# Splitting of one output-projection weight unit moved from the Pool engine to ScalarE and VectorE, with Pool held back around it

A Trainium2 kernel in raw Bass, reviewed for correctness before it was run.

## The reference

~~~python
import math
import jax, jax.numpy as jnp
from jax import lax
import numpy as np
D_MODEL = 1024
BATCH = 1
SEQ = 1024
DEPTH = 1
N_MEM = 256
D_FF = 2816
D_POOL = 512
POOL_WINDOWS = (2, 4, 8, 16)
N_POOL_GROUPS = len(POOL_WINDOWS)
POOL_GROUP = D_POOL // N_POOL_GROUPS
D_SSM = 256
SSM_GROUP = 16
N_SSM_GROUPS = D_SSM // SSM_GROUP
SSM_STATE = 64
N_XHEADS = 4
XHEAD_DIM = D_MODEL // N_XHEADS
D_IN = D_POOL + D_SSM + 2 * D_MODEL
EPS = 1e-6
kernel_name = "hybrid_pool_s5_gated_encoder_layer"
def _rms_norm(v, g):
    vf = v.astype(jnp.float32)
    r = lax.rsqrt(jnp.mean(vf * vf, axis=-1, keepdims=True) + EPS)
    return (vf * r).astype(v.dtype) * g
def _swiglu(u, w_gate, w_up, w_down):
    return (jax.nn.silu(u @ w_gate) * (u @ w_up)) @ w_down
def _centred_pool_minus_self(v, window):
    L = v.shape[1]
    left = window // 2
    right = window - 1 - left
    c = jnp.concatenate([jnp.zeros_like(v[:, :1]), jnp.cumsum(v, axis=1)], axis=1)
    t = jnp.arange(L)
    lo = jnp.clip(t - left, 0, L)
    hi = jnp.clip(t + right + 1, 0, L)
    s = jnp.take(c, hi, axis=1) - jnp.take(c, lo, axis=1)
    cnt = (hi - lo).astype(jnp.float32)[None, :, None]
    return s / cnt - v
def _pool_mixer(p, pool_w, pool_scale):
    B_, L, _ = p.shape
    pf = p.astype(jnp.float32)
    groups = [
        _centred_pool_minus_self(pf[..., g * POOL_GROUP:(g + 1) * POOL_GROUP], w)
        for g, w in enumerate(POOL_WINDOWS)
    ]
    pooled = jnp.stack(groups, axis=2).astype(p.dtype)
    mixed = jnp.einsum('blgc,gcd->blgd', pooled, pool_w)
    return mixed.reshape(B_, L, D_POOL) * pool_scale
def _complex_linear_combine(e1, e2):
    a1r, a1i, b1r, b1i = e1
    a2r, a2i, b2r, b2i = e2
    ar = a2r * a1r - a2i * a1i
    ai = a2r * a1i + a2i * a1r
    br = a2r * b1r - a2i * b1i + b2r
    bi = a2r * b1i + a2i * b1r + b2i
    return (ar, ai, br, bi)
def _s5_bidirectional(s, a_re, a_im, log_dt, b_re, b_im, c_re, c_im, d_skip):
    B_, L, _ = s.shape
    uf = s.astype(jnp.float32).reshape(B_, L, N_SSM_GROUPS, SSM_GROUP)
    y = uf * d_skip.astype(jnp.float32).reshape(N_SSM_GROUPS, SSM_GROUP)
    for direction in range(2):
        ar = a_re[direction].astype(jnp.float32)
        ai = a_im[direction].astype(jnp.float32)
        dt = jnp.exp(log_dt[direction].astype(jnp.float32))[:, None]
        mag = jnp.exp(dt * ar)
        ang = dt * ai
        abr = mag * jnp.cos(ang)
        abi = mag * jnp.sin(ang)
        den = ar * ar + ai * ai
        nr = abr - 1.0
        qr = (nr * ar + abi * ai) / den
        qi = (abi * ar - nr * ai) / den
        br = b_re[direction].astype(jnp.float32)
        bi = b_im[direction].astype(jnp.float32)
        bbr = qr[..., None] * br - qi[..., None] * bi
        bbi = qr[..., None] * bi + qi[..., None] * br
        bur = jnp.einsum('gph,blgh->blgp', bbr, uf)
        bui = jnp.einsum('gph,blgh->blgp', bbi, uf)
        a_r = jnp.broadcast_to(abr, bur.shape)
        a_i = jnp.broadcast_to(abi, bur.shape)
        _, _, xr, xi = lax.associative_scan(
            _complex_linear_combine, (a_r, a_i, bur, bui), axis=1, reverse=(direction == 1))
        cr = c_re[direction].astype(jnp.float32)
        ci = c_im[direction].astype(jnp.float32)
        y = y + jnp.einsum('ghp,blgp->blgh', cr, xr) - jnp.einsum('ghp,blgp->blgh', ci, xi)
    return y.reshape(B_, L, D_SSM).astype(s.dtype)
def _cross_attention(u, mem_n, w_q, w_kv, w_xo):
    B_, L, _ = u.shape
    M = mem_n.shape[1]
    q = (u @ w_q).reshape(B_, L, N_XHEADS, XHEAD_DIM)
    kv = mem_n @ w_kv
    k = kv[..., :D_MODEL].reshape(B_, M, N_XHEADS, XHEAD_DIM)
    v = kv[..., D_MODEL:].reshape(B_, M, N_XHEADS, XHEAD_DIM)
    scores = jnp.einsum('blhd,bmhd->bhlm', q.astype(jnp.float32), k.astype(jnp.float32)) / math.sqrt(XHEAD_DIM)
    probs = jax.nn.softmax(scores, axis=-1).astype(u.dtype)
    o = jnp.einsum('bhlm,bmhd->blhd', probs, v).reshape(B_, L, D_MODEL)
    return o @ w_xo
def setup_inputs(seed: int = 0) -> dict:
    key = jax.random.key(seed)
    ks = iter(jax.random.split(key, 48))
    f32 = jnp.float32
    def nrm(shape, scale):
        return jax.random.normal(next(ks), shape, f32) * scale
    def gain(shape):
        return 1.0 + 0.02 * jax.random.normal(next(ks), shape, f32)
    L_ = DEPTH
    G, P, H = N_SSM_GROUPS, SSM_STATE, SSM_GROUP
    inp = {}
    inp['x'] = jax.random.normal(next(ks), (BATCH, SEQ, D_MODEL), f32)
    inp['mem'] = jax.random.normal(next(ks), (BATCH, N_MEM, D_MODEL), f32)
    inp['ffn1_norm'] = gain((L_, D_MODEL))
    inp['ffn1_w_gate'] = nrm((L_, D_MODEL, D_FF), D_MODEL ** -0.5)
    inp['ffn1_w_up'] = nrm((L_, D_MODEL, D_FF), D_MODEL ** -0.5)
    inp['ffn1_w_down'] = nrm((L_, D_FF, D_MODEL), D_FF ** -0.5)
    inp['mix_norm'] = gain((L_, D_MODEL))
    inp['w_in'] = nrm((L_, D_MODEL, D_IN), D_MODEL ** -0.5)
    inp['pool_w'] = nrm((L_, N_POOL_GROUPS, POOL_GROUP, POOL_GROUP), POOL_GROUP ** -0.5)
    inp['pool_scale'] = gain((L_, D_POOL))
    inp['w_pool_proj'] = nrm((L_, D_POOL, D_MODEL), D_POOL ** -0.5)
    a_re = -0.5 + 0.01 * jax.random.normal(next(ks), (L_, 2, G, P), f32)
    a_im = math.pi * jnp.arange(P, dtype=f32) + 0.01 * jax.random.normal(next(ks), (L_, 2, G, P), f32)
    inp['ssm_a_re'] = a_re
    inp['ssm_a_im'] = a_im
    inp['ssm_log_dt'] = jax.random.uniform(next(ks), (L_, 2, G), f32, math.log(1e-3), math.log(1e-1))
    inp['ssm_b_re'] = nrm((L_, 2, G, P, H), (2.0 * H) ** -0.5)
    inp['ssm_b_im'] = nrm((L_, 2, G, P, H), (2.0 * H) ** -0.5)
    inp['ssm_c_re'] = nrm((L_, 2, G, H, P), (2.0 * P) ** -0.5)
    inp['ssm_c_im'] = nrm((L_, 2, G, H, P), (2.0 * P) ** -0.5)
    inp['ssm_d'] = nrm((L_, D_SSM), 1.0)
    inp['w_glu_val'] = nrm((L_, D_SSM, D_MODEL), D_SSM ** -0.5)
    inp['w_glu_gate'] = nrm((L_, D_SSM, D_MODEL), D_SSM ** -0.5)
    inp['w_mix_out'] = nrm((L_, D_MODEL, D_MODEL), D_MODEL ** -0.5)
    inp['xattn_norm'] = gain((L_, D_MODEL))
    inp['mem_norm'] = gain((L_, D_MODEL))
    inp['w_q'] = nrm((L_, D_MODEL, D_MODEL), D_MODEL ** -0.5)
    inp['w_kv'] = nrm((L_, D_MODEL, 2 * D_MODEL), D_MODEL ** -0.5)
    inp['w_xo'] = nrm((L_, D_MODEL, D_MODEL), D_MODEL ** -0.5)
    inp['ffn2_norm'] = gain((L_, D_MODEL))
    inp['ffn2_w_gate'] = nrm((L_, D_MODEL, D_FF), D_MODEL ** -0.5)
    inp['ffn2_w_up'] = nrm((L_, D_MODEL, D_FF), D_MODEL ** -0.5)
    inp['ffn2_w_down'] = nrm((L_, D_FF, D_MODEL), D_FF ** -0.5)
    inp['final_norm'] = gain((D_MODEL,))
    return inp
def reference(x, mem, ffn1_norm, ffn1_w_gate, ffn1_w_up, ffn1_w_down,
              mix_norm, w_in, pool_w, pool_scale, w_pool_proj,
              ssm_a_re, ssm_a_im, ssm_log_dt, ssm_b_re, ssm_b_im, ssm_c_re, ssm_c_im, ssm_d,
              w_glu_val, w_glu_gate, w_mix_out,
              xattn_norm, mem_norm, w_q, w_kv, w_xo,
              ffn2_norm, ffn2_w_gate, ffn2_w_up, ffn2_w_down, final_norm):
    h = x
    for l in range(DEPTH):
        h = h + 0.5 * _swiglu(_rms_norm(h, ffn1_norm[l]), ffn1_w_gate[l], ffn1_w_up[l], ffn1_w_down[l])
        u = _rms_norm(h, mix_norm[l])
        proj = u @ w_in[l]
        p = proj[..., :D_POOL]
        s = proj[..., D_POOL:D_POOL + D_SSM]
        g_pool = proj[..., D_POOL + D_SSM:D_POOL + D_SSM + D_MODEL]
        g_ssm = proj[..., D_POOL + D_SSM + D_MODEL:]
        z_pool = _pool_mixer(p, pool_w[l], pool_scale[l]) @ w_pool_proj[l]
        y_ssm = jax.nn.gelu(_s5_bidirectional(s, ssm_a_re[l], ssm_a_im[l], ssm_log_dt[l],
                                              ssm_b_re[l], ssm_b_im[l], ssm_c_re[l], ssm_c_im[l], ssm_d[l]))
        z_ssm = (y_ssm @ w_glu_val[l]) * jax.nn.sigmoid(y_ssm @ w_glu_gate[l])
        merged = jax.nn.sigmoid(g_pool) * z_pool + jax.nn.sigmoid(g_ssm) * z_ssm
        h = h + merged @ w_mix_out[l]
        h = h + _cross_attention(_rms_norm(h, xattn_norm[l]), _rms_norm(mem, mem_norm[l]),
                                 w_q[l], w_kv[l], w_xo[l])
        h = h + 0.5 * _swiglu(_rms_norm(h, ffn2_norm[l]), ffn2_w_gate[l], ffn2_w_up[l], ffn2_w_down[l])
    return _rms_norm(h, final_norm)
_drawn_inputs = setup_inputs
def setup_inputs(seed=0):
    import zlib
    import numpy as np
    out = dict(_drawn_inputs(seed))
    spreads = {}
    factors = {'ffn1_norm': 6.446,
     'mix_norm': 5.587,
     'pool_scale': 6.9,
     'ssm_a_re': 64.0,
     'ssm_a_im': 28.928,
     'ssm_log_dt': 29.72,
     'ssm_b_re': 40.832,
     'ssm_b_im': 40.928,
     'ssm_c_re': 40.584,
     'ssm_c_im': 39.968,
     'xattn_norm': 8.0,
     'mem_norm': 8.0,
     'ffn2_norm': 27.736,
     'final_norm': 8.438}
    for name, (base, spread) in spreads.items():
        noise = np.random.default_rng([zlib.crc32(name.encode()), seed]).standard_normal(out[name].shape)
        drawn = base * np.exp(spread * noise) if base else spread * noise
        out[name] = __import__('jax').numpy.asarray(drawn.astype(out[name].dtype))
    for name, factor in factors.items():
        out[name] = (out[name] * factor).astype(out[name].dtype)
    return out
~~~

## The kernel before

This version passed the check below.

Parts that the change does not touch are left out, as marked.

~~~python
import numpy as np
import concourse.bass as bass
from concourse import mybir
from contextlib import ExitStack
F32 = mybir.dt.float32
F32R = mybir.dt.float32r
ALU = mybir.AluOpType
ACT = mybir.ActivationFunctionType
AX = mybir.AxisListType.X
P = 128
D = 1024
L = 1024
KT = D // P
HALF = 512
F_FF = 2816
FT = F_FF // P
N_MEM = 256
HEADS = 4
HD = D // HEADS
WINDOWS = (2, 4, 8, 16)
PAD = max(WINDOWS) // 2
G = 16
HG = 16
S = 64
T = P // HG
NC = L // T
PAIRS = G // 2
COLS = 2 * PAIRS
DIAGS = 2 * T - 1
EPS = 1e-6
RING = 6
KV_BUFFER = (0, 1, 2, 3, 0, 1, 2, 3, 0, 1, 2, 4, 0, 1, 2, 4)
KP, FP, MP = KT // 2, FT // 2, KT // 2
EARLY_GATES = 2
LATE_GLU = 2
MERGED_SPLITS = ((0,), (1,), (2, 3), ())
INV_2PI = float(np.float32(1 / (2 * np.pi)))
ROUND = 1.5 * 2.0 ** 23
TWO_PI_HI = 6.28125
TWO_PI_LO = float(np.float32(2 * np.pi - 6.28125))
PI_IN = 3.1415925
GU_ORDER = ("w11", "w12", "s2", "s1", "w22", "s3", "s4")
GU_FIRST = ("s1", "s2", "s3", "w22", "w11", "w12", "s4")
GU_X = {"w11": ("b", 0), "w12": ("b", 1), "s4": ("b", 2), "s1": ("t", 0), "s3": ("t", 1), "w22": ("t", 2), "s2": ("t", 3)}
GU_N = 7 * FT
COPIES_FIRST, ADDS_FIRST, ADDS = 2, 9, 7
def combined_first(f, n):
    return f == 1 and n == 0
TURN_AT = ((5, 0), (5, 2), (5, 4), (5, 6), (7, 0), (7, 2), (7, 4), (7, 6))
KERN_AT = ((11, 0), (11, 1), (15, 0), (15, 1))
TURN_OUT = tuple((n + (i + 2) // 7, (i + 2) % 7) for n, i in TURN_AT)
DN = (((0,), 0, (((0, 1), 1), ((1, 1), 1)), 2),
      ((2, 3, 1), 1, (((1, 0), 1), ((1, 1), -1)), 0),
      ((2, 0, -1), 3, (((1, 1), 1),), 1),
# ... lines 55 to 58 left out
ACT_CHUNKS = ((0, 2), (2, 4), (4, 6), (6, 8), (8, 10))
DN_TARGETS = [sum(len(x[2]) for x in DN[:k]) for k in range(len(DN) + 1)]
DN_N = len(DN) * FP
DN_STEPS, DN_BANKS, DN_EVACS = len(DN) * (FP - 1), len(DN) * MP, DN_TARGETS[-1] * MP
LAST_STEPS, LAST_SUMS, LAST_SPREAD, LAST_ROOT = 4, 1, 3, 73
LAST_ODD, LAST_ODD_ADDS = (58, 59, 60, 62), (63, 64, 66)
LAST_EVEN, LAST_EVEN_ADDS = (67, 68), (71, 72)
POOL_SECOND, POOL_FIRST = (4, 5, 6, 7), (5, 7)
ODD_FIRST = (1, 3, 5, 7, 0, 2, 4, 6)
SUMS_AT, SPREAD_AT = (1, 3), (1, 6)
# ... lines 69 to 80 left out
RING_USES = [bank_ring(f) for f in range(2)]
BANK_AT = [{use: k for k, use in enumerate(uses)} for uses in RING_USES]
# ... lines 83 to 90 left out
class Pass:
    def __init__(self, kind, key, halves, raw):
        self.kind, self.key, self.halves, self.raw = kind, key, halves, raw
        self.landed, self.load_after, self.after, self.part = [], 0, [], 0
        self.high = self.sum = 0
        self.low = self.release = None
def stage_units():
    kv = [("v", k) for k in range(KT)] + [("k", m) for m in range(KT)]
    mix = [("w_in", 4), ("w_in", 5)] + [("w_in", m) for m in range(4)] + [("w_in", 6 + m) for m in range(KT)]
# ... lines 100 to 106 left out
def weight_plan():
# ... lines 108 to 110 left out
    at = units = unit_hi = high = sums = 0
    def take(kind, key, count, raw, low_by="pool"):
        nonlocal at
        at += at % count
        op = Pass(kind, key, [(at + k) % RING for k in range(count)], raw)
        at += count
        op.after = [holder[h].release for h in op.halves if holder[h]]
        for h in op.halves:
            holder[h] = op
        lows[low_by] += 1
        op.low = low_by, lows[low_by]
        ops.append(op)
        return op
    def arrive(raw, loads):
        after = sorted({x for r in raw for x in last_read[r] if x})
        for r in raw:
            landed[r] += 16 * loads
        return after, [(r, landed[r]) for r in raw]
    def arrive_part(r, part):
        landed[r + 4 * part] += 16
        return [last_read[r][part]], [(r + 4 * part, landed[r + 4 * part])]
    def unit():
        nonlocal units, unit_hi
        op = take("unit", units, 2, [units % 2])
        op.load_after, op.landed = arrive(op.raw, 1)
        units, unit_hi = units + 1, unit_hi + 1
        op.high, op.release = unit_hi, ("used", units)
        last_read[op.raw[0]] = [op.low, op.low]
    def ffn(f):
        nonlocal high, sums
        for n in range(FT):
            raw = [2 * ((n + 1 - f) % 2), 2 * ((n + 1 - f) % 2) + 1]
            after, where = arrive(raw, 1)
            order = GU_FIRST if combined_first(f, n) else GU_ORDER
            for i, name in enumerate(order):
                op = take("gu", (f, n, i, name), 1, raw)
                op.load_after, op.landed = after, where
                high += 1
                op.high, op.release = high, ("gstep", GU_N * f + 7 * n + i + 1)
                if name[0] == "s":
                    op.sum = sums + {"s1": 1, "s2": 2, "s3": 3, "s4": 5 if combined_first(f, n) else 4}[name]
            sums += 5 if combined_first(f, n) else 4
            for r in raw:
                last_read[r] = [op.low, op.low]
# ... lines 155 to 157 left out
                r = (first + (kp // 2 if s == 0 else (FP + 1) // 2 + (s - 1) * FP + kp)) % 4
                part = kp % 2 if s == 0 else 0
                after, where = arrive_part(r, part) if s == 0 else arrive([r], len(w[:2]))
                op = take("dn", (f, s, kp), 1, [r], "dve" if len(w) > 1 else "pool")
                op.load_after, op.landed, op.part = after, where, part
                high += 1
                op.high = high
                if len(w) > 1:
                    sums += 1
                    op.sum = sums
                op.release = (("dbank", DN_BANKS * f + MP * (s + 1)) if kp == FP - 1 else
                              ("dstep", DN_STEPS * f + (FP - 1) * s + kp + 1))
                if s == 0:
                    last_read[r][part] = op.low
                else:
                    last_read[r] = [op.low, op.low]
    _, rest = stage_units()
    ffn(0)
    for _ in rest:
        unit()
    ffn(1)
    return ops
def build(nc, a):
    ctx = ExitStack()
    with ctx:
        def sem(name):
            return ctx.enter_context(nc.semaphore(name))
        def tensors(where, specs):
            return [where.enter_context(nc.sbuf_tensor(n, s, d)) for n, s, d in specs]
        w_hi, w_lo, raw = tensors(ctx, [("w_hi", [P, RING, KP, P], F32R), ("w_lo", [P, RING, KP, P], F32R),
                                        ("raw", [P, 2, D], F32)])
        acc = tensors(ctx, [("acc", [P, L], F32)])[0]
        with ExitStack() as v:
            diag_hi, diag_lo = tensors(v, [("diag_hi", [P, L], F32R), ("diag_lo", [P, L], F32R)])
        sq, rn = tensors(ctx, [("sq", [P, L], F32), ("rn", [P, L], F32)])
        gains, ones, ident = tensors(ctx, [("gains", [P, 6, KT], F32), ("ones", [P, P], F32), ("ident", [P, P], F32)])
        ones_r, norm_hi, nidx, turn8 = tensors(ctx, [("ones_r", [P, P], F32R), ("norm_hi", [P, L // P], F32R),
                                                     ("nidx", [P, NC], F32), ("turn8", [P, COLS], F32)])
# ... lines 196 to 250 left out
        ps = [ctx.enter_context(nc.psum_tensor(f"ps{i}", [P, 2, HALF], F32)) for i in range(4)]
        def scratch(name, shape, dt=F32):
            return nc.dram_tensor(name, shape, dt).ap()
# ... lines 254 to 274 left out
            ("v_hi_written", "v_lo_written", "v_stored", "keys_hi_written", "keys_lo_written", "keys_stored",
             "last_keys_stored"))
        s_msq, s_total, s_fac, s_fsp, s_mg, s_mn, s_xn = (sem(n) for n in
            ("mem_squared", "squares_totalled", "norm_on_diagonals", "first_norm_spread", "mem_scaled", "mem_normed",
             "x_normed"))
        s_pd, s_pa, s_den = sem("ssm_angles_ready"), sem("ssm_functions_done"), sem("ssm_denominators_done")
        s_small, s_kept, s_gains = sem("ssm_small_step"), sem("ssm_small_kept"), sem("gains_loaded")
        s_ee, s_turned, s_eout = sem("e_written"), sem("e_turned"), sem("e_copied")
        s_ca, s_kern, s_kout, s_kfinal = (sem(n) for n in
            ("f_written", "kernels_done", "kernels_copied", "kernels_final"))
        s_rot, s_trig = sem("rotation_ready"), sem("rotation_functions_done")
        s_hspill, s_hload, s_pw, s_sst, s_uld = (sem(n) for n in
            ("h_spilled", "h_reloaded", "pool_w_loaded", "s_stored", "u_loaded"))
        s_step = [sem("ssm_step_loaded0"), sem("ssm_step_loaded1")]
        s_yst, s_yld = [sem("y_stored0"), sem("y_stored1")], sem("y_loaded")
        s_k_in, s_v_in = [sem("k_loaded0"), sem("k_loaded1")], [sem("v_loaded0"), sem("v_loaded1")]
        s_final, s_out = sem("out_half_final"), sem("out_stored")
        s_scaled, s_rows, s_pfinal = sem("gain_applied"), sem("factors_copied"), sem("out_half_final_by_pool")
        s_prob, s_mixed = sem("probabilities_normalised"), sem("mixed_hi_written")
        s_tile, s_xf, s_xd, s_xt_hi, s_xt_lo, s_xb_hi, s_xb_lo, s_sq, s_sqadd = (sem(n) for n in
            ("x_tile_final", "x_scaled", "x_blocks_summed", "t_hi_written", "t_lo_written", "b_hi_written",
             "b_lo_written", "squared", "squares_added"))
        s_diag, s_spread, s_rn = sem("diag_written"), sem("norm_spread"), sem("norm_kept")
        s_gcopy, s_gadd, s_gate, s_silu, s_act, s_actst, s_act_g, s_gstore = (sem(n) for n in
            ("gu_bank_copied", "gu_bank_added", "gate_scaled", "silu_written", "act_written", "act_stored",
             "act_in_gate_written", "act_in_gate_stored"))
        s_acts = [[sem(f"acts_loaded{b}_{c}") for c in range(len(ACT_CHUNKS))] for b in range(4)]
        s_xre, s_a_hi, s_a_lo, s_dev = (sem(n) for n in ("x_reloaded", "act_hi_written", "act_lo_written", "dn_bank_added"))
        s_bgo, s_bhi, s_bsq, s_badd = (sem(n) for n in ("h_tiles_final", "next_hi_written", "h_squared", "h_squares_added"))
        block = ctx.enter_context(nc.Block())
        sums = ps[3]
        finished = {}
        plan = weight_plan()
        ffn_ops = [[op for op in plan if op.kind != "unit" and op.key[0] == f] for f in range(2)]
        assert all(len(x) == GU_N + DN_N for x in ffn_ops)
        def gu_op(f, n, i):
            return ffn_ops[f][7 * n + i]
        def dn_op(f, d):
            return ffn_ops[f][GU_N + d]
        def unit_views(op):
            h = op.halves[0]
            return [w[:, h:h + 2].rearrange("p r k c -> p (r k) c") for w in (w_hi, w_lo)]
        def raw_half(r):
            return raw[:, r] if r < 2 else raw2[:, r - 2]
        def raw_block(op, b):
            return raw_half(op.raw[b // 2])[:, (b % 2) * HALF:(b % 2 + 1) * HALF]
        def raw_part(op, k):
            return raw_half(op.raw[0])[:, (op.part + k) * HALF:(op.part + k + 1) * HALF]
        def block_of(op):
            f, n, _, name = op.key
            if not combined_first(f, n):
                return {"w11": 0, "w12": 1, "w22": 3, "s1": 2, "s2": 0, "s3": 2, "s4": 1}[name]
            return {"w11": 0, "w12": 1, "w22": 3, "s1": 2, "s2": 2, "s3": 2, "s4": 2}[name]
        def act_home(s, kp):
# ... lines 329 to 354 left out
        NCA = PAIRS * (T + 1) * HG
# ... lines 356 to 366 left out
        NT = PAIRS * NC
        t_c, t_s = tables[:, 6 * L:7 * L], tables[:, 7 * L:8 * L]
        assert NT == L
        PL = {n: start_room[:, at:at + w] for n, at, w in (
            ("ar", 0, COLS), ("ai", COLS, COLS), ("ld", 2 * COLS, COLS))}
        o = 3 * COLS
        NE = COLS * (T + 1)
# ... lines 374 to 383 left out
        N_KEPT = 2 * NE + 2 * COLS * HG
        assert N_KEPT <= L
        KEPT_AT, KV_ROOM = 5 * L, 2 * L
# ... lines 387 to 413 left out
        def _(pe):
# ... lines 415 to 430 left out
            def wait_low(op):
                by, count = op.low
                pe.wait_ge(s_w_low[by], count)
            def take_unit():
                op = next(passes)
# ... lines 436 to 444 left out
            def wait_dve():
                pe.wait_ge(s_d2p, ready.add())
            def three(out, whi, wlo, xhi, xlo, first, last, cols, done=False):
                for c, (o_c, x_c) in enumerate(cols):
# ... lines 449 to 452 left out
            HALVES = [(lambda t, c=c: t[:, c, :], lambda x, c=c: x[:, c * HALF:(c + 1) * HALF]) for c in range(2)]
# ... lines 454 to 487 left out
            def ffn(f):
# ... lines 489 to 536 left out
                def first_pass(op, kp):
                    if kp == 0:
                        wait_bank("gu", 0, op.key[2])
                        wait_low(op)
                    gu_pass(op, ffn_bank(f, "gu", 0, op.key[2]), kp)
# ... lines 542 to 773 left out
            def glu(j):
                if j == 0:
                    wait_dve()
                whi, wlo = take_unit()
                for m2 in range(2):
                    for gv in range(2):
                        product(whi, wlo, y_hi, y_lo, 2, t0=4 * m2 + 2 * gv)
                        finished["glu value" if gv else "glu gate", 2 * j + m2] = prod.n
                owed[0] += 1
            for j in range(KT // 2):
                unit_product(ua_hi, ua_lo)
                unit_product(ua_hi, ua_lo)
                if j < LATE_GLU:
                    glu(j)
            for j in range(LATE_GLU, KT // 2):
                glu(j)
            for m in range(KT):
                unit_product(ua_hi, ua_lo, each=wait_dve if m == 0 else None, order=range(KT - 1, -1, -1))
            def scores(j):
                hd, c = j // 2, j % 2
                pair = take_pair()
                if c == 0:
                    pe.wait_ge(s_q, 2 * (hd + 1))
                    pe.wait_ge(s_k_in[hd % 2], 32 * (hd // 2 + 1))
                for t in range(4):
                    cols = slice(c * HALF + t * P, c * HALF + (t + 1) * P)
                    out = pair[:, t // 2, (t % 2) * N_MEM:(t % 2 + 1) * N_MEM]
                    for d in range(2):
                        qh, ql = ua_hi[:, 2 * hd + d, cols], ua_lo[:, 2 * hd + d, cols]
                        mm(out, qh, k_hi[:, hd % 2, d], d == 0, False)
                        mm(out, qh, k_lo[:, hd % 2, d], False, False)
                        mm(out, ql, k_hi[:, hd % 2, d], False, d == 1, done=(d == 1 and t == 3))
                finished["scores", j] = prod.n
            def turn(j):
                pair = take_pair()
                pe.wait_ge(s_prob, j + 1)
                for t in range(4):
# ... lines 811 to 847 left out
            def heads_ready():
                k = next(tile)
                if k == 0:
                    pe.wait_ge(s_free, finished["attend", 2 * HEADS - 3])
                if k == KT - 2:
                    wait_dve()
# ... lines 854 to 862 left out
        def _(sp):
# ... lines 864 to 886 left out
            def room(op):
                for by, count in op.load_after:
                    sp.wait_ge(s_w_low[by], count)
            def load_kv(u):
                b = KV_BUFFER[u]
# ... lines 892 to 920 left out
            for op in plan:
                if op.kind == "unit":
                    room(op)
                    sp.dma_start(raw_half(op.raw[0]), a["weights"][op.key]).then_inc(raw_landed[op.raw[0]], 16)
                elif op.kind == "gu":
                    f, n, i, _ = op.key
                    if i:
                        continue
                    if n == 1:
# ... lines 930 to 939 left out
                        else:
                            sp.wait_ge(s_prod, finished["w_xo"])
                    if f == 0 and n == 2:
                        store_keys(3)
# ... lines 944 to 952 left out
                    for q, r in enumerate(op.raw):
                        sp.dma_start(raw_half(r), a[f"gu{f + 1}"][n, :, 2 * q:2 * q + 2, :].rearrange("p b x -> p (b x)")
                                     ).then_inc(raw_landed[r], 16)
                else:
                    f, s, kp = op.key
                    before_down(f, s * FP + kp)
                    room(op)
                    for k, b in enumerate(DN[s][0][:2]):
                        sp.dma_start(raw_part(op, k), a[f"dn{f + 1}"][b, kp]).then_inc(raw_landed[op.landed[0][0]], 16)
            second = [m for m in range(KT) if m not in POOL_SECOND]
            for k, m in enumerate(second):
# ... lines 964 to 966 left out
                sp.wait_ge(s_pfinal, k + 1)
                sp.dma_start(a["out"][m, :, HALF:L], h[:, m, HALF:L]).then_inc(s_out, 16)
            for k, m in enumerate(m for m in range(KT) if m not in POOL_FIRST):
                sp.wait_ge(s_final, len(second) + k + 1)
                sp.dma_start(a["out"][m, :, 0:HALF], h[:, m, 0:HALF]).then_inc(s_out, 16)
            sp.wait_ge(s_out, 16 * 2 * KT)
        @block.gpsimd
        def _(pool):
            add = nc.gpsimd.tensor_tensor
            def landed(op, k=None):
                for r, count in op.landed if k is None else op.landed[k:k + 1]:
                    pool.wait_ge(raw_landed[r], count)
            def low(op, src):
                h = op.halves[0]
                hi, lo = (w[:, h].rearrange("p k c -> p (k c)") for w in (w_hi, w_lo))
                pool.wait_ge(s_w_high, op.high)
                add(lo, src, hi.bitcast(F32), op=ALU.subtract).then_inc(s_w_low["pool"], 1)
            def unit(op):
                hi, lo = (w.rearrange("p k c -> p (k c)") for w in unit_views(op))
                src = raw_half(op.raw[0])
                landed(op)
                for name, count in op.after:
                    pool.wait_ge(released[name], count)
                if op.key == late_unit:
                    pool.wait_ge(s_prob, 2 * HEADS)
                nc.gpsimd.tensor_scalar(hi, src, 1.0, 0.0, ALU.mult, ALU.add).then_inc(s_w_hi, 1)
                pool.wait_ge(s_w_hi, op.high)
                add(lo, src, hi.bitcast(F32), op=ALU.subtract).then_inc(s_w_low["pool"], 1)
            def product(ops):
                by = {op.key[3]: op for op in ops}
                b = [raw_block(ops[0], k) for k in range(4)]
                n_sum = by["s1"].sum
                def total(out, x, y, op=ALU.add):
                    add(out, x, y, op=op).then_inc(s_w_sum, 1)
                def lower(name):
                    low(by[name], b[block_of(by[name])])
                late = ops[0].key[:2] == (1, 1)
# ... lines 1004 to 1009 left out
                if combined_first(*ops[0].key[:2]):
                    lower("s1")
                    pool.wait_ge(s_w_low["pool"], by["s1"].low[1])
                    total(b[2], b[2], b[0])
                    lower("s2")
                    pool.wait_ge(s_w_low["pool"], by["s2"].low[1])
                    pool.wait_ge(s_w_sum, n_sum + 1)
                    total(b[2], b[2], b[3], ALU.subtract)
                    lower("s3")
                    lower("w22")
                    pool.wait_ge(s_w_low["pool"], by["w22"].low[1])
                    pool.wait_ge(s_w_sum, n_sum + 2)
                    total(b[3], b[3], b[1])
# ... lines 1023 to 1028 left out
                else:
                    if not late:
                        lower("w11")
                    pool.wait_ge(s_w_low["pool"], by["w11"].low[1])
                    pool.wait_ge(s_w_sum, n_sum)
                    total(b[0], b[0], b[2])
                    lower("w12")
                    lower("s2")
                    lower("s1")
                    pool.wait_ge(s_w_low["pool"], by["s1"].low[1])
                    pool.wait_ge(s_w_sum, n_sum + 1)
                    total(b[2], b[0], b[3], ALU.subtract)
                    pool.wait_ge(s_w_low["pool"], by["w12"].low[1])
                    total(b[1], b[1], b[0])
                    lower("w22")
# ... lines 1044 to 1129 left out
        def _(act):
# ... lines 1131 to 1144 left out
            def finished_product(*name):
                act.wait_ge(s_prod, finished[name])
                return pair_at(finished[name] - 1)
            for dst, n in ((ones, "ones"), (ident, "ident")):
# ... lines 1149 to 1172 left out
            def block_high(op):
                if op.sum:
                    act.wait_ge(s_w_sum, op.sum)
                else:
                    for r, count in op.landed:
                        act.wait_ge(raw_landed[r], count)
                for name, count in op.after:
                    act.wait_ge(released[name], count)
                src = raw_block(op, block_of(op)) if op.kind == "gu" else raw_part(op, 0)
                nc.scalar.activation(w_hi[:, op.halves[0]].rearrange("p k c -> p (k c)"), src, ACT.Copy).then_inc(s_w_high, 1)
            def ffn(f, gi, weights_at, beside=lambda n, i: None, next_hi=None):
                ops = ffn_ops[f]
                gain = lambda m: gains[:, gi, m:m + 1]
                two = lambda t: t.rearrange("p (c x) -> p c x", c=2)
                X = (sq, rn)
                def square(m, dst):
                    nc.scalar.activation(dst[:], h[:, m], ACT.Square).then_inc(s_sq, 1)
                def splits(key):
                    for op in ops[weights_at.get(key, slice(0, 0))]:
                        block_high(op)
                def opening_raw():
                    for k in range(KP):
                        for j in range(2):
                            m = 2 * k + j
                            act.wait_ge(s_tile, m + 1)
                            if k and j == 0:
                                act.wait_ge(s_sqadd, m - 1)
                            nc.scalar.activation(X[j][:], h[:, m], ACT.Copy, scale=gain(m)).then_inc(s_xf, 1)
                            splits(("tile", m))
                        for j in range(2):
                            act.wait_ge(s_xd, 4 * (KP * f + k) + 2 * j + 2)
                            nc.scalar.activation(xt_hi[:, 2 * j:2 * j + 2, k], two(X[j]), ACT.Copy).then_inc(s_xt_hi, 1)
                        splits(("kp", k))
                        if k < KP - 1:
# ... lines 1207 to 1220 left out
                def block(k, b):
                    m, at = 2 * k + (b > 0), slice(HALF, L) if b == 2 else slice(0, HALF)
                    nc.scalar.activation(xb_hi[:, b, k], h[:, m, at], ACT.Copy, scale=gain(m)).then_inc(s_xb_hi, 1)
                def keys_high(j):
                    act.wait_ge(s_kvused, KT + 2 * j + 2)
                    nc.scalar.activation(k_out(j)[0], key_bank(j), ACT.Copy).then_inc(s_khi, 1)
                def values_high(t):
                    act.wait_ge(s_kvused, KT)
                    act.wait_ge(s_total, 2)
                    nc.scalar.activation(v_out(t)[0], ps[t][:], ACT.Copy, scale=mem_rows[:, t:t + 1]).then_inc(s_vhi, 1)
                def b_high(k):
                    act.wait_ge(s_xn, 2 * k + 2)
                    nc.scalar.activation(xb_hi[:, 0, k], h[:, 2 * k, 0:HALF], ACT.Copy).then_inc(s_xb_hi, 1)
                    nc.scalar.activation(xb_hi[:, 1:3, k], two(h[:, 2 * k + 1]), ACT.Copy).then_inc(s_xb_hi, 1)
                def t_high(k):
                    for j in range(2):
                        act.wait_ge(s_xd, 4 * k + 2 * j + 2)
                        nc.scalar.activation(xt_hi[:, 2 * j:2 * j + 2, k], two(h[:, 2 * k + j]), ACT.Copy).then_inc(s_xt_hi, 1)
                def opening_normalised():
                    act.wait_ge(s_fsp, 2)
                    act.wait_ge(s_pd, 3)
                    nc.scalar.activation(rn[:, 0:N_KEPT], start_room[:, KEPT_AT:KEPT_AT + N_KEPT], ACT.Copy).then_inc(s_kept, 1)
                    splits(("b", 0))
                    b_high(0)
# ... lines 1245 to 1266 left out
                def copy(dst, n, i):
                    act.wait_ge(s_gstep, GU_N * f + 7 * n + i + 1)
                    nc.scalar.activation(dst, ffn_bank(f, "gu", n, i), ACT.Copy).then_inc(s_gcopy, 1)
                def silu(p, t):
                    if f == 0:
# ... lines 1272 to 1277 left out
                for n in range(FT):
                    F = [(f_g[:, 0], f_g[:, 1]), (acc[:], sq[:])][n % 2]
# ... lines 1280 to 1324 left out
                else:
                    for c, tiles in ((1, POOL_SECOND), (0, POOL_FIRST)):
                        for m in tiles:
                            at = slice(c * HALF, (c + 1) * HALF)
                            nc.scalar.activation(h[:, m, at], h[:, m, at], ACT.Copy, scale=gains[:, 5, m:m + 1]).then_inc(s_scaled, 1)
                    for q in range(MP):
                        act.wait_ge(s_bgo, KT + 2 * MP + q + 1)
# ... lines 1332 to 1339 left out
            def factor_rows(c):
                act.wait_ge(s_fsp, 3 if c else 5)
                nc.scalar.activation(pool_factors(c), last_bank(1, c), ACT.Copy).then_inc(s_rows, 1)
            def first_acts(f, i):
                last = GU_N * f + 7 * (FT - 1)
# ... lines 1345 to 1372 left out
            def act_high(f, d):
# ... lines 1374 to 1378 left out
                else:
                    name, count = dn_op(f, d - 4).release
                    act.wait_ge(released[name], count)
                nc.scalar.activation(xt_hi[:, 3, d % 4], src, ACT.Copy).then_inc(s_a_hi, 1)
            def square_next(f, q, m):
                if q > 2:
                    act.wait_ge(s_badd, (KT - 2) * f + q - 2)
                nc.scalar.activation((acc if q == 0 else (rn, sq)[q % 2])[:], h[:, m], ACT.Square).then_inc(s_bsq, 1)
            def finish_odd(d, f, next_hi, gi):
                first = FP * 5 + 5
                if first <= d < first + 2 * MP and (d - first) % 2 == 0:
                    m = d - first + 1
                    act.wait_ge(s_bgo, KT * f + m // 2 + 1)
                    if next_hi is not None:
                        nc.scalar.activation(next_hi[:, m], h[:, m], ACT.Copy, scale=gains[:, gi, m:m + 1]).then_inc(s_bhi, 1)
                if first + 2 * MP <= d < first + 4 * MP and (d - first) % 2 == 0:
                    q = (d - first) // 2 - MP
# ... lines 1396 to 1478 left out
            mixed_high(2)
            act.wait_ge(s_prod, finished["pool mix", 3])
            load_step(1)
            for m in range(1, EARLY_GATES):
# ... lines 1483 to 1503 left out
                    one(z_c[:, j % 2, m2], z_c[:, j % 2, m2], ACT.Sigmoid)
            def glu(m):
                run(z_b[:, m % 2], finished_product("glu gate", m)[:].rearrange("p c n -> p (c n)"), ACT.Sigmoid)
            for j in range(LATE_GLU):
                last_gate(j)
                for m2 in range(2):
                    glu(2 * j + m2)
            for j in range(LATE_GLU, KT // 2):
                last_gate(j)
            for m in range(2 * LATE_GLU, KT):
                for k in MERGED_SPLITS[m - 2 * LATE_GLU]:
                    high(k)
                if m >= 2 * LATE_GLU + 2:
                    act.wait_ge(s_free, finished["glu value", m - 2])
                glu(m)
            for m in range(4, KT):
                wait_dve()
                high(m)
            for m in range(KT):
                load(h[:, m], d_h[m], s_hload)
            boundary(ub_hi, 2)
            for m in range(KT):
                load(d_h[m], h[:, m], s_hspill)
            root()
            act.wait_ge(s_hspill, 16 * KT * 2)
            act.wait_ge(s_vstore, 32)
            act.wait_ge(s_keyst, 32 * (KT // 2 - 1))
            act.wait_ge(s_lastst, 32)
            def load_k(hd):
                for src, dst in ((d_kv_hi, k_hi), (d_kv_lo, k_lo)):
                    load(dst[:, hd % 2].bitcast(F32), src[0].rearrange("p (m t) -> p m t", m=KT)[:, 2 * hd:2 * hd + 2],
                         s_k_in[hd % 2])
            def load_v(hd):
                for src, dst in ((d_kv_hi, v_hi), (d_kv_lo, v_lo)):
                    load(dst[:, hd % 2].bitcast(F32), src[1].rearrange("p (m d) -> p m d", m=2)[:, :, hd * HD:(hd + 1) * HD],
                         s_v_in[hd % 2])
            for hd in range(2):
# ... lines 1541 to 1578 left out
        def _(dve):
# ... lines 1580 to 1788 left out
            def boundary(dst_hi, dst_lo, gi, new):
                def low(m):
                    wait_act()
                    stt(dst_lo[:, m], h[:, m], gains[:, gi, m:m + 1], dst_hi[:, m].bitcast(F32),
# ... lines 1793 to 1816 left out
            def ffn(f, gi, new=None, behind=lambda n: None, next_lo=None):
# ... lines 1818 to 1825 left out
                def x_sums(k, x, y):
# ... lines 1827 to 1829 left out
                    v.tensor_tensor(x[:, C0], x[:, C0], x[:, C1], ALU.subtract).then_inc(s_xd, 1)
                    dve.wait_ge(s_xd, count + 1)
                    v.tensor_tensor(x[:, C1], y[:, C1], x[:, C1], ALU.subtract).then_inc(s_xd, 1)
                    dve.wait_ge(s_xd, count + 2)
# ... lines 1834 to 1922 left out
                if combined_first(f, 0):
                    F = [f_g[:, 0], f_g[:, 1]]
# ... lines 1925 to 1942 left out
                def scale(n, t):
                    F = [(f_g[:, 0], f_g[:, 1]), (acc[:], sq[:])][n % 2]
# ... lines 1945 to 1960 left out
                for n in range(f, FT):
                    F = [(f_g[:, 0], f_g[:, 1]), (acc[:], sq[:])][n % 2]
# ... lines 1963 to 2092 left out
            def w_low(f, d):
                op = dn_op(f, d)
                if op.low[0] == "dve":
                    h = op.halves[0]
                    hi, lo = (w[:, h].rearrange("p k c -> p (k c)") for w in (w_hi, w_lo))
                    dve.wait_ge(s_w_high, op.high)
                    v.tensor_tensor(lo, raw_part(op, 0), hi.bitcast(F32), ALU.subtract).then_inc(s_w_low["dve"], 1)
            def evacuate(f, s, mp):
                dve.wait_ge(s_dbank, DN_BANKS * f + MP * s + mp + 1)
# ... lines 2102 to 2106 left out
            def next_low(f, q, m, dst_lo, gi):
                if m >= KT - 2:
                    by, count = dn_op(f, DN_N - 2 if m == KT - 1 else DN_N - 3).low
                    dve.wait_ge(s_w_low[by], count)
                dve.wait_ge(s_bhi, q + 1)
                stt(dst_lo[:, m], h[:, m], gains[:, gi, m:m + 1], ua_hi[:, m].bitcast(F32), ALU.mult, ALU.subtract, tally=to_pe)
# ... lines 2113 to 2142 left out
            def pool(g):
# ... lines 2144 to 2157 left out
                if g >= 2:
                    dve.wait_ge(s_prod, finished["pool mix", g - 2])
                hi, lo = pooled[:, g % 2, 0], pooled[:, g % 2, 1]
                cp(hi, nxt[:, PAD:PAD + L])
# ... lines 2162 to 2171 left out
            def gate(m):
                tt(merged[:, KT - 1 - m], wait_product(), rn[:], tally=free)
                first()
            def project(m):
                tt(merged[:, KT - 1 - m], merged[:, KT - 1 - m], wait_product(), tally=free)
            gate(0)
            pool_mixed(2)
# ... lines 2179 to 2238 left out
                if j >= LATE_GLU:
                    first()
            for j in range(LATE_GLU):
                last_gate(j)
                for _ in range(2):
                    wait_act()
                for m2 in range(2):
                    glu(j, m2)
            for j in range(LATE_GLU, KT // 2):
                last_gate(j)
            for _ in range(KT - 2 * LATE_GLU):
                wait_act()
            for m in range(2 * LATE_GLU, KT):
                for k in MERGED_SPLITS[m - 2 * LATE_GLU]:
                    merged_low(k)
                glu(m // 2, m % 2)
            for k in range(4, KT):
                merged_low(k)
            dve.wait_ge(s_hload, 16 * KT)
            boundary(ub_hi, ub_lo, 2, lambda m: residual(m, 1.0))
            q_ready = Tally(s_q)
            def evac_q(m, product=None, factor=rn[:], tally=free):
                tt(sq[:], wait_product() if product is None else product, factor, tally=tally)
                first()
                wait_act()
                tt(ua_lo[:, m], sq[:], ua_hi[:, m].bitcast(F32), ALU.subtract, tally=q_ready)
            probs = Tally(s_prob)
            def scores_max(j):
                pair = wait_product()
                assert prod.n == finished["scores", j]
                low = stat[:, j % 2]
                link(v.tensor_reduce(low[:, 0], pair.rearrange("p (t n) -> p t n", t=4), AX, ALU.max))
                ts(low[:, 1], low[:, 0], -(HD ** -0.5), None, tally=to_act)
            def scores_read():
                wait_act()
                first(free)
            def normalise(j):
                low = stat[:, j % 2]
                link(v.reciprocal(low[:, 0], low[:, 2]))
                tt(prob[:, j % 2], prob[:, j % 2], low[:, 0].unsqueeze(2).to_broadcast([P, 4, N_MEM]), tally=probs)
            def low_half(lo, hi):
                pair = wait_product()
                wait_act()
# ... lines 2282 to 2352 left out
def kernel(**inputs):
# ... lines 2354 to 2356 left out
    A = np.ascontiguousarray
# ... lines 2358 to 2378 left out
    arrays["eye"] = np.tile(np.eye(HG, dtype=np.float32), (2, 1))
# ... lines 2380 to 2386 left out
    aps = {n: nc.dram_tensor(f"in_{n}", x.shape, F32, kind="ExternalInput").ap() for n, x in arrays.items()}
    aps["out"] = nc.dram_tensor("out", (KT, P, L), F32, kind="ExternalOutput").ap()
# ... lines 2389 to 2392 left out
~~~

## The change

One weight unit of the mixing output projection, `("mix_out", 1)`, is no longer split into its high and low parts by Pool. ScalarE writes the high half between its splits of the merged activations, and VectorE subtracts to get the low half right after its last merged split. Pool skips that unit and waits until VectorE has finished the merged splits, so the two engines do not compete for SBUF access at that point. The weight plan records the new owner, so that the waits of PE and of the loading queue follow the right semaphore.

~~~diff
--- before.py
+++ after.py
@@ -32,8 +32,9 @@
 KV_BUFFER = (0, 1, 2, 3, 0, 1, 2, 3, 0, 1, 2, 4, 0, 1, 2, 4)
 KP, FP, MP = KT // 2, FT // 2, KT // 2
 EARLY_GATES = 2
 LATE_GLU = 2
+BESIDE_SPLITS = ("mix_out", 1)
 MERGED_SPLITS = ((0,), (1,), (2, 3), ())
 INV_2PI = float(np.float32(1 / (2 * np.pi)))
 ROUND = 1.5 * 2.0 ** 23
 TWO_PI_HI = 6.28125
@@ -128,13 +129,13 @@
         return after, [(r, landed[r]) for r in raw]
     def arrive_part(r, part):
         landed[r + 4 * part] += 16
         return [last_read[r][part]], [(r + 4 * part, landed[r + 4 * part])]
-    def unit():
+    def unit(by="pool"):
         nonlocal units, unit_hi
-        op = take("unit", units, 2, [units % 2])
+        op = take("unit", units, 2, [units % 2], by)
         op.load_after, op.landed = arrive(op.raw, 1)
-        units, unit_hi = units + 1, unit_hi + 1
+        units, unit_hi = units + 1, unit_hi + (by == "pool")
         op.high, op.release = unit_hi, ("used", units)
         last_read[op.raw[0]] = [op.low, op.low]
     def ffn(f):
         nonlocal high, sums
@@ -172,10 +173,10 @@
                 else:
                     last_read[r] = [op.low, op.low]
     _, rest = stage_units()
     ffn(0)
-    for _ in rest:
-        unit()
+    for key in rest:
+        unit("dve" if key == BESIDE_SPLITS else "pool")
     ffn(1)
     return ops
 def build(nc, a):
     ctx = ExitStack()
@@ -289,8 +290,9 @@
         s_yst, s_yld = [sem("y_stored0"), sem("y_stored1")], sem("y_loaded")
         s_k_in, s_v_in = [sem("k_loaded0"), sem("k_loaded1")], [sem("v_loaded0"), sem("v_loaded1")]
         s_final, s_out = sem("out_half_final"), sem("out_stored")
         s_scaled, s_rows, s_pfinal = sem("gain_applied"), sem("factors_copied"), sem("out_half_final_by_pool")
+        s_beside = sem("unit_hi_written_by_act")
         s_prob, s_mixed = sem("probabilities_normalised"), sem("mixed_hi_written")
         s_tile, s_xf, s_xd, s_xt_hi, s_xt_lo, s_xb_hi, s_xb_lo, s_sq, s_sqadd = (sem(n) for n in
             ("x_tile_final", "x_scaled", "x_blocks_summed", "t_hi_written", "t_lo_written", "b_hi_written",
              "b_lo_written", "squared", "squares_added"))
@@ -306,8 +308,9 @@
         finished = {}
         plan = weight_plan()
         ffn_ops = [[op for op in plan if op.kind != "unit" and op.key[0] == f] for f in range(2)]
         assert all(len(x) == GU_N + DN_N for x in ffn_ops)
+        beside_splits = next(op for op in plan if op.kind == "unit" and stage_units()[1][op.key] == BESIDE_SPLITS)
         def gu_op(f, n, i):
             return ffn_ops[f][7 * n + i]
         def dn_op(f, d):
             return ffn_ops[f][GU_N + d]
@@ -788,8 +791,10 @@
             for j in range(LATE_GLU, KT // 2):
                 glu(j)
             for m in range(KT):
                 unit_product(ua_hi, ua_lo, each=wait_dve if m == 0 else None, order=range(KT - 1, -1, -1))
+                if m == 0:
+                    finished["merged split"] = ready.n
             def scores(j):
                 hd, c = j // 2, j % 2
                 pair = take_pair()
                 if c == 0:
@@ -981,8 +986,11 @@
                 hi, lo = (w[:, h].rearrange("p k c -> p (k c)") for w in (w_hi, w_lo))
                 pool.wait_ge(s_w_high, op.high)
                 add(lo, src, hi.bitcast(F32), op=ALU.subtract).then_inc(s_w_low["pool"], 1)
             def unit(op):
+                if op.low[0] == "dve":
+                    pool.wait_ge(s_d2p, finished["merged split"])
+                    return
                 hi, lo = (w.rearrange("p k c -> p (k c)") for w in unit_views(op))
                 src = raw_half(op.raw[0])
                 landed(op)
                 for name, count in op.after:
@@ -1518,8 +1526,16 @@
                 glu(m)
             for m in range(4, KT):
                 wait_dve()
                 high(m)
+                if m == 4:
+                    op = beside_splits
+                    for r, count in op.landed:
+                        act.wait_ge(raw_landed[r], count)
+                    for name, count in op.after:
+                        act.wait_ge(released[name], count)
+                    nc.scalar.activation(unit_views(op)[0].rearrange("p k c -> p (k c)"), raw_half(op.raw[0]), ACT.Copy
+                                         ).then_inc(s_beside, 1)
             for m in range(KT):
                 load(h[:, m], d_h[m], s_hload)
             boundary(ub_hi, 2)
             for m in range(KT):
@@ -2253,8 +2269,12 @@
                     merged_low(k)
                 glu(m // 2, m % 2)
             for k in range(4, KT):
                 merged_low(k)
+            op = beside_splits
+            hi, lo = (w.rearrange("p k c -> p (k c)") for w in unit_views(op))
+            dve.wait_ge(s_beside, 1)
+            v.tensor_tensor(lo, raw_half(op.raw[0]), hi.bitcast(F32), ALU.subtract).then_inc(s_w_low["dve"], 1)
             dve.wait_ge(s_hload, 16 * KT)
             boundary(ub_hi, ub_lo, 2, lambda m: residual(m, 1.0))
             q_ready = Tally(s_q)
             def evac_q(m, product=None, factor=rn[:], tally=free):
~~~

## The check

The check is the build for the chip, then a run in the instruction-level simulator with its race detector on. The run must end, and the outputs must be finite and agree with the reference within bounds. The ways it can end:

A. it passes
B. a data race: two accesses to the same memory (SBUF, PSUM or DRAM) that nothing orders, a PSUM bank conflict among them
C. a semaphore race: a wait that different increments can meet, or an increment or clear that is not ordered with a wait and can change what the wait sees
D. deadlock or hang: instructions wait on each other for ever, whether the build finds the cycle, the simulator stops, or the run times out
E. NaN or inf turns up in an output or on the way
F. wrong values: finite, but they differ from the reference by more than the check allows
G. a read of memory that was never written or still holds another tile's data, or an access out of bounds
H. the build refuses the kernel: no space, an operand or instruction that the hardware rules do not allow, or a check of the builder such as low-precision accumulation
I. the chip stops the program with an error

## The review, before the run

**Counters in the plan.** `unit("dve")` passes `by` to `take`, so `op.low` becomes ("dve", n), where n is FFN 0's VectorE low count plus one. VectorE makes these increments in program order: FFN 0's `w_low`, then the new subtract, then FFN 1's `w_low`. Later counts rise by one and so do the increments. `lows["pool"]` skips the unit, and Pool returns without incrementing. `unit_hi + (by == "pool")` keeps `s_w_hi` in step with Pool's actual increments. ScalarE signals `s_beside`, not `s_w_high`, so `op.high` in FFN 1 is unaffected.

**Ring halves.** RING is 6 and a unit takes 2 halves, so the holder before mix_out 1 is the unit three earlier. By PE's consumption order that is glu 2. ScalarE waits for `op.after`, the ("used", …) release of glu 2, before it writes `w_hi`. VectorE writes `w_lo` after `s_beside`, which carries that order on; the existing `w_low` likewise relies only on `s_w_high`. mix_out 4 reuses the halves on Pool after PE's release of mix_out 1, and PE can read mix_out 1 only after the VectorE low.

**Raw buffer.** mix_out 1 uses the raw half that glu 3 used, and its load waits for Pool's low of glu 3. ScalarE waits for `raw_landed`. mix_out 3 loads into the same half, with `load_after` ("dve", n), which SP handles through `s_w_low[by]`. That low follows `s_beside`, so both readers are finished. No later load can meet ScalarE's `raw_landed` wait early.

**Deadlock, ScalarE.** At `m == 4` ScalarE has already consumed the gate products of all glu units. PE has therefore run glu 3, and Pool has split it. The load of mix_out 1 can proceed. The `owed[0] += 1` after glu 2 suggests its release rides on a following matmul, and glu 3's matmuls come next. Nothing ScalarE waits for needs mix_out 0 to run.

**Deadlock, Pool.** `finished["merged split"]` is `ready.n` after the first mix_out product, whose `each=wait_dve` covers the eight merged lows. MERGED_SPLITS gives 0 to 3 and the last loop 4 to 7, so there are eight. Those lows need ScalarE's `high` and the glu products, whose weights Pool split earlier in its order. mix_out 0 is also split before the hold. Pool then resumes with mix_out 2, which PE takes after mix_out 1. VectorE's new wait on `s_beside` needs only ScalarE, which issues that copy before `high(5)`. There is no cycle.

**PE.** `wait_low` reads both parts of `op.low`. The body of `take_unit` is left out. If it named the Pool semaphore directly, PE could read an unfinished `w_lo`. The helper sits beside it and already serves mixed owners, so this is unlikely.

**Trace order.** `finished` is filled in the PE block, and the SP block already reads it later. Pool's block follows, so the key exists.

**Shapes and numerics.** Views are `[P, 1024]`, as in Pool's path. ScalarE Copy into F32R and VectorE subtract into F32R with `hi.bitcast(F32)` are both used in the FFN. All operands start at partition 0. The VectorE page of the Trainium skill warns that same-engine order does not make a read after a write safe; no following VectorE instruction reads this `lo`.

**Helper state.** The new instructions bypass the tallies between ScalarE and VectorE, so `wait_act` and `wait_dve` counts are unchanged. The new locals `op`, `hi` and `lo` replace nothing that is visible.

**Least trust.** The lookup `stage_units()[1][op.key] == BESIDE_SPLITS` depends on left-out lines that name and order the units. A wrong name would raise in the build. A reversed mix_out order would make ScalarE wait for a unit PE cannot reach. PE's forward loop over `m` and the plan's index keys argue against both.

Chances: A 88%, B 3%, C 1%, D 4%, E 0.5%, F 1%, G 0.5%, H 1.5%, I 0.5%.

Forecast: A

## The result

The version passed the check. It also gave the right result on a Trainium2 chip.

## An earlier try

An earlier version of this change failed with a semaphore race:

~~~text
SemaphoreRace: Activation (I-14528) increments semaphore 112:unit_hi_written from 31 to 32 and is not ordered after Pool (I-12195)'s wait for it >= 31, which can be met by Pool (I-12193) (incremented it to 31) and also by this update: on hardware the wait may pass after either.
~~~

From that version to this one:

~~~diff
--- before.py
+++ after.py
@@ -128,19 +128,19 @@
             landed[r] += 16 * loads
         return after, [(r, landed[r]) for r in raw]
     def arrive_part(r, part):
         landed[r + 4 * part] += 16
         return [last_read[r][part]], [(r + 4 * part, landed[r + 4 * part])]
     def unit(by="pool"):
         nonlocal units, unit_hi
         op = take("unit", units, 2, [units % 2], by)
         op.load_after, op.landed = arrive(op.raw, 1)
-        units, unit_hi = units + 1, unit_hi + 1
+        units, unit_hi = units + 1, unit_hi + (by == "pool")
         op.high, op.release = unit_hi, ("used", units)
         last_read[op.raw[0]] = [op.low, op.low]
     def ffn(f):
         nonlocal high, sums
         for n in range(FT):
             raw = [2 * ((n + 1 - f) % 2), 2 * ((n + 1 - f) % 2) + 1]
             after, where = arrive(raw, 1)
             order = GU_FIRST if combined_first(f, n) else GU_ORDER
             for i, name in enumerate(order):
@@ -285,18 +285,19 @@
             ("f_written", "kernels_done", "kernels_copied", "kernels_final"))
         s_rot, s_trig = sem("rotation_ready"), sem("rotation_functions_done")
         s_hspill, s_hload, s_pw, s_sst, s_uld = (sem(n) for n in
             ("h_spilled", "h_reloaded", "pool_w_loaded", "s_stored", "u_loaded"))
         s_step = [sem("ssm_step_loaded0"), sem("ssm_step_loaded1")]
         s_yst, s_yld = [sem("y_stored0"), sem("y_stored1")], sem("y_loaded")
         s_k_in, s_v_in = [sem("k_loaded0"), sem("k_loaded1")], [sem("v_loaded0"), sem("v_loaded1")]
         s_final, s_out = sem("out_half_final"), sem("out_stored")
         s_scaled, s_rows, s_pfinal = sem("gain_applied"), sem("factors_copied"), sem("out_half_final_by_pool")
+        s_beside = sem("unit_hi_written_by_act")
         s_prob, s_mixed = sem("probabilities_normalised"), sem("mixed_hi_written")
         s_tile, s_xf, s_xd, s_xt_hi, s_xt_lo, s_xb_hi, s_xb_lo, s_sq, s_sqadd = (sem(n) for n in
             ("x_tile_final", "x_scaled", "x_blocks_summed", "t_hi_written", "t_lo_written", "b_hi_written",
              "b_lo_written", "squared", "squares_added"))
         s_diag, s_spread, s_rn = sem("diag_written"), sem("norm_spread"), sem("norm_kept")
         s_gcopy, s_gadd, s_gate, s_silu, s_act, s_actst, s_act_g, s_gstore = (sem(n) for n in
             ("gu_bank_copied", "gu_bank_added", "gate_scaled", "silu_written", "act_written", "act_stored",
              "act_in_gate_written", "act_in_gate_stored"))
         s_acts = [[sem(f"acts_loaded{b}_{c}") for c in range(len(ACT_CHUNKS))] for b in range(4)]
@@ -1527,19 +1528,19 @@
                 wait_dve()
                 high(m)
                 if m == 4:
                     op = beside_splits
                     for r, count in op.landed:
                         act.wait_ge(raw_landed[r], count)
                     for name, count in op.after:
                         act.wait_ge(released[name], count)
                     nc.scalar.activation(unit_views(op)[0].rearrange("p k c -> p (k c)"), raw_half(op.raw[0]), ACT.Copy
-                                         ).then_inc(s_w_hi, 1)
+                                         ).then_inc(s_beside, 1)
             for m in range(KT):
                 load(h[:, m], d_h[m], s_hload)
             boundary(ub_hi, 2)
             for m in range(KT):
                 load(d_h[m], h[:, m], s_hspill)
             root()
             act.wait_ge(s_hspill, 16 * KT * 2)
             act.wait_ge(s_vstore, 32)
             act.wait_ge(s_keyst, 32 * (KT // 2 - 1))
@@ -2265,19 +2266,19 @@
                 wait_act()
             for m in range(2 * LATE_GLU, KT):
                 for k in MERGED_SPLITS[m - 2 * LATE_GLU]:
                     merged_low(k)
                 glu(m // 2, m % 2)
             for k in range(4, KT):
                 merged_low(k)
             op = beside_splits
             hi, lo = (w.rearrange("p k c -> p (k c)") for w in unit_views(op))
-            dve.wait_ge(s_w_hi, op.high)
+            dve.wait_ge(s_beside, 1)
             v.tensor_tensor(lo, raw_half(op.raw[0]), hi.bitcast(F32), ALU.subtract).then_inc(s_w_low["dve"], 1)
             dve.wait_ge(s_hload, 16 * KT)
             boundary(ub_hi, ub_lo, 2, lambda m: residual(m, 1.0))
             q_ready = Tally(s_q)
             def evac_q(m, product=None, factor=rn[:], tally=free):
                 tt(sq[:], wait_product() if product is None else product, factor, tally=tally)
                 first()
                 wait_act()
                 tt(ua_lo[:, m], sq[:], ua_hi[:, m].bitcast(F32), ALU.subtract, tally=q_ready)
~~~

## Which parts matter

Each of these was run through the same check:

- the change without its part at lines 985 to 985 (from `hi, lo = (w.rearrange("p k c -> p (k c)") for w in unit_views(op))`) of the kernel before: failed with a data race ("RaceCondition: Single-core race (core 0) / READ(w_hi) without proper synchronization with prior op WRITE(w_hi) which is Pool instruction #435, but this READ is only synchronized with Pool instructions through #433. / Prior Instruction I-12199 :  PL TensorScalarPtr wait:S[w_used]>=29 out=[dt.float32r@w_hi_set:[[3072, 128], [1, 1024]]] in=[dt.float32@raw_set+1024:[[2048, 128], [1, 1024]], 1, 0] op0=AluOpType.mult reverse0=False op1=AluOpType.add reverse1=False apply_transpose=False is_tensor_scalar_addr=False is_scalar_tensor_tensor=False is_tensor_tensor_")
- the change without its part at lines 1522 to 2257 (from `for m in range(KT):`) of the kernel before: deadlocked ("DeadlockException: Deadlock detected! / simulate(): machine quiescent with 19 timeline(s) still parked — deadlock: /   core 0 I-10761: parked on SemWait { wait: SyncWait { sync_type: semaphore, id: 116, ant_name: Some("w_lo_written_by_dve"), wait_mode: sem_ge_imm, wait_value: Some(56), wait_reg: None }, receive_overhead_ns: 0 }")

## Why

**A semaphore of its own for the high half.** The earlier try decides this point. There, ScalarE signalled the new high half on `s_w_hi`, which Pool also raises and waits on. The tool reported that ScalarE's raise from 31 to 32 was "not ordered after Pool (I-12195)'s wait for it >= 31".

Pool's wait is the one between its own two steps for a unit, `pool.wait_ge(s_w_hi, op.high)`. For this copy ScalarE adds waits for the landed raw data and for an old release by PE. Neither shows that Pool has passed its wait. If ScalarE's increment arrived while the count was 30, it would bring the count to 31, and Pool could subtract from a high half not yet written. Now `.then_inc(s_beside, 1)` has one increment and `dve.wait_ge(s_beside, 1)` one waiter, and in the printed code only Pool raises `s_w_hi`.

**The count beside it.** The new semaphore needs `unit_hi + (by == "pool")`. With the old `+ 1`, every later unit's `op.high` would be one above Pool's own increments. Pool's next wait would then never be met (not run).

**One owner of the unit.** The early return in Pool's `unit` removes Pool's write. With it and the hold in front of it both removed, the run failed on `w_hi`: the Pool write that waits `S[w_used]>=29`, from `raw_set+1024`, raced with a read synchronised with Pool only through #433. The operands fit the plan: an odd-numbered unit uses raw half 1, and release 29 belongs to the unit three places before the one numbered 31. The excerpt does not name the reading engine.

**The low half's count.** `take(..., by)` gives the unit a count on `s_w_low["dve"]`. With the ScalarE and VectorE insertions both removed, an instruction stayed parked on `w_lo_written_by_dve` at 56. The plan still promised that count, and nothing in the mixing stage produced it. VectorE's next increments come in the second FFN's `w_low`. VectorE reaches that after the attention's `wait_product` calls, which need PE past this unit, so the count does not come. The tool line does not say which of the two was parked.

The same count protects the raw buffer. The next load into it waits in `room` through `s_w_low[by]`. VectorE's subtract follows `s_beside`, so both readers have finished by then.

**Weight ring.** ScalarE waits for `op.after` before writing the high half, and VectorE's write of the low half follows through `s_beside`. By reading, ScalarE's earlier wait for the last glu gate product, which PE computes after the old holder's matmuls, already gives the same order for the high half here; no run dropped the `released[name]` wait.

**No cycle.** ScalarE's copy stands after its whole `glu(m)` loop. PE has by then issued the gate products of all glu units, so the old holder's release does not depend on anything ScalarE does later.

Pool's hold waits for `finished["merged split"]`, recorded after PE's first output-projection product. It counts merged lows that need no unit Pool has yet to split. A count taken after the next stage's waits would hold back a unit PE needs first, and the kernel would hang (not run).

**Not settled.** No run removed only `pool.wait_ge(s_d2p, finished["merged split"])`. By reading, it is there for speed and correctness does not need it. No run shows that the change is faster. The body of `take_unit` is left out, but the clean run with the race detector on implies that PE's read of the low half is ordered.

## On a chip

This version also ran right on a Trainium2 chip, so the simulator pass was confirmed for the timing met there; other interleavings rest on the semaphores in the code. The Trainium skill's SBUF page says a VectorE instruction with two SBUF inputs and a GpSimd instruction that reads SBUF contend for a shared port, and the one that starts second blocks until the first ends; it describes this as a delay. No timing is shown.

## The review in hindsight

The forecast was right. The step that decided it was the counter check: "`unit_hi + (by == "pool")` keeps `s_w_hi` in step with Pool's actual increments", together with the observation that ScalarE signals `s_beside`. The ring and raw-buffer tracing also agrees with the tool's operands: release 29 and raw half 1.

One point is left unsaid. The sentence "ScalarE signals `s_beside`, not `s_w_high`, so `op.high` in FFN 1 is unaffected." is true, and it sets the new semaphore against the FFN's one. The other sensitive neighbour was `s_w_hi`, which Pool both raises and waits on in `unit`. The review checked that the numbers match. It did not say that a second engine raising `s_w_hi` without order could break Pool's own wait even with matching totals. That is the fault of the earlier try, and it could be read from `unit` together with ScalarE's two waits.

## What to carry to other kernels

When one piece of work moves to another engine, do not let the new engine raise the counting semaphore on which the old engine still waits for its own increments, if the new increment is not ordered after such a wait and can meet it in place of one of them. Matching totals are not enough, because an unordered increment can meet the wrong wait. Give the moved step its own semaphore, take it out of the old counter, and check that the old owner really skips its write. The new owner must also produce every count the plan hands to consumers.
